# A change to a kernel

A Trainium2 kernel in Tile. Each change is traced through the code before it is run; then its result is given, and at the end why.

## The inputs

From the reference program:

~~~python
D_MODEL = 1024
BATCH = 1
SEQ = 512
DEPTH = 1
D_BRANCH = 512
N_BRANCHES = 3
EPS = 1e-6
GMLP_CHUNK = 128
GMLP_GROUPS = 4
GMLP_GDIM = D_BRANCH // GMLP_GROUPS
GLA_HEADS = 4
GLA_DK = D_BRANCH // 2 // GLA_HEADS
GLA_DV = D_BRANCH // GLA_HEADS
GLA_GATE_RANK = 16
GLA_GATE_TAU = 16.0
GLA_CHUNK = 64
DSA_HEADS = 4
DSA_HDIM = D_BRANCH // DSA_HEADS
DSA_IDX_HEADS = 4
DSA_IDX_DIM = 64
DSA_QBLOCK = 128
DSA_TOPK_MAX = 256
N_BUCKETS = 32
MAX_DISTANCE = 128
N_GROUPS = 4
EXPERTS_PER_GROUP = 4
N_EXPERTS = N_GROUPS * EXPERTS_PER_GROUP
D_EXPERT = 256
TOPK_IN_GROUP = 2
IN_SIZES = (
    D_BRANCH, D_BRANCH,
    GLA_HEADS * GLA_DK, GLA_HEADS * GLA_DK,
    GLA_HEADS * GLA_DV, GLA_HEADS * GLA_DV,
    GLA_GATE_RANK,
    DSA_HEADS * DSA_HDIM, DSA_HEADS * DSA_HDIM, DSA_HEADS * DSA_HDIM,
    DSA_IDX_HEADS * DSA_IDX_DIM, DSA_IDX_DIM, DSA_IDX_HEADS,
    N_BRANCHES * D_MODEL,
)
N_IN = sum(IN_SIZES)
N_META = 16
BLOCK_Q = 128
META_PAD = BLOCK_Q - N_META
def setup_inputs(seed=0):
    out = dict(first_inputs(seed))
    for name, value in second_inputs(seed + 1).items():
        if name != "x":
            out[name + "_2"] = value
    return out
def setup_inputs(seed=0):
    import zlib
    import numpy as np
    out = dict(_drawn_inputs(seed))
    spreads = {}
    factors = {'gmlp_ln_g': 4.503,
     'gmlp_ln_b': 22.964,
     'gmlp_b_s': 2.959,
     'gla_b_gate': 6.052,
     'gla_norm_g': 3.163,
     'dsa_qnorm_g': 8.0,
     'dsa_knorm_g': 8.0,
     'b_branch_gate': 4.775,
     'b_group': 51.369,
     'b_router': 44.499,
     'b_forget_2': 4.888,
     'g_ffn2_post_2': 3.684,
     'rel_bias': 4.629}
    for name, (base, spread) in spreads.items():
        noise = np.random.default_rng([zlib.crc32(name.encode()), seed]).standard_normal(out[name].shape)
        drawn = base * np.exp(spread * noise) if base else spread * noise
        out[name] = __import__('jax').numpy.asarray(drawn.astype(out[name].dtype))
    for name, factor in factors.items():
        out[name] = (out[name] * factor).astype(out[name].dtype)
    return out
~~~

## The kernel

This version passes the check below. Parts that the changes do not touch are left out, as marked.

~~~python
import math
from contextlib import ExitStack
import numpy as np
import concourse.bass as bass
import concourse.tile as tile
from concourse import mybir
from concourse._compat import with_exitstack
import concourse._compat as _compat
def _quiet(msg, *args, **kwargs):
    pass
_compat.warn_once_per_call_stack = _quiet
try:
    _compat.log.warn_once_per_call_stack = _quiet
    bass.log.warn_once_per_call_stack = _quiet
except Exception:
    pass
F32 = mybir.dt.float32
F32R = mybir.dt.float32r
I32 = mybir.dt.int32
AF = mybir.ActivationFunctionType
OP = mybir.AluOpType
AX = mybir.AxisListType
S = 512
D = 1024
KT = 8
EPS = 1e-6
NMETA = 16
L2 = S + NMETA
FF = 2816
FT = FF // 128
VEC = {}
def _vec_layout():
    pos = 0
    for name, n in (
        ("c", 8), ("b_mod", 48), ("g_norm1", 8), ("g_norm2", 8), ("gla_norm_g", 1),
# ... lines 36 to 38 left out
    ):
        VEC[name] = (pos, n)
        pos += n
    return pos
NVEC = _vec_layout()
def _fm(w):
    k, n = w.shape
    return w.reshape(k // 128, 128, n // 128, 128).transpose(2, 1, 0, 3).reshape(n // 128, 128, k)
def _tm(w):
    k = w.shape[0]
    return w.reshape(k // 256, 2, 128, 512).transpose(0, 2, 1, 3).reshape(k // 256, 128, 1024)
def _t5_buckets(n):
    d = np.arange(n)
    large = 16 + (np.log(np.maximum(d, 16).astype(np.float32) / np.float32(16))
                  / np.float32(math.log(8.0)) * np.float32(16)).astype(np.int32)
    return np.where(d < 16, d, np.minimum(large, 31))
def _prep(inp):
    f = {k: np.asarray(v) for k, v in inp.items()}
    o = {}
    x = f["x"][0]
    o["xT"] = np.ascontiguousarray(x.T.reshape(KT, 128, S).transpose(1, 0, 2))
    vec = np.zeros((128, NVEC), np.float32)
    for name, (p, n) in VEC.items():
        vec[:, p:p + n] = f[name].reshape(n, 128).T
    o["vec"] = vec
    wm = f["w_mod"][0].reshape(8, 128, 6, 1024)
    o["wmod"] = np.ascontiguousarray(wm.transpose(2, 0, 1, 3))
    w = f["w_in"][0]
    au, av, gq, gk, gv, gr, ga, dq, dk, dv, diq, dik, diw, gates = np.split(
        w, np.cumsum([512, 512, 256, 256, 512, 512, 16, 512, 512, 512, 256, 64, 4])[:].tolist(), axis=1)
    misc = np.zeros((D, 128), np.float32)
    misc[:, 0:64] = dik
    misc[:, 64:80] = ga
    misc[:, 96:100] = diw
    parts = [_fm(np.concatenate([diq, misc, dq, dk], 1)), _tm(dv),
             _fm(np.concatenate([gq, gk, gr], 1)), _tm(gv),
             _fm(au), _tm(av)]
    br = f["w_branch"][0]
    for n in range(3):
        b = br[n].reshape(4, 128, 4, 2, 128).transpose(2, 1, 3, 0, 4).reshape(4, 128, 1024)
        g = _fm(gates[:, n * 1024:(n + 1) * 1024])
# ... lines 80 to 86 stand in the diff
    o["gmlp_b_s"] = f["gmlp_b_s"][0].reshape(1, 512)
    g2 = np.zeros((16, 512), np.float32)
    g2[:, :256] = f["gla_w_gate2"][0]
    o["gla_w2"] = g2[:, :256].copy()
    o["gla_b_gate"] = f["gla_b_gate"]
    o["rel_bias"] = f["rel_bias"]
    bk = _t5_buckets(256)
    e = np.zeros((32, 384), np.float32)
    for u in range(383):
# ... lines 96 to 106 stand in the diff
    for i in (1, 2):
        w = f[f"w_ffn{i}_in_2"][0].reshape(8, 128, 2, FT, 128)
        o[f"wf{i}"] = np.ascontiguousarray(w.transpose(3, 2, 1, 0, 4).reshape(2 * FT, 128, 1024))
        w = f[f"w_ffn{i}_out_2"][0]
        o[f"wo{i}"] = np.ascontiguousarray(
            w.reshape(FT, 128, 8, 128).transpose(2, 1, 0, 3).reshape(8, 128, FF))
    q, k, v, fg, cb, cc, ci, ga, gc = np.split(
        f["w_in_2"][0], np.cumsum([512, 512, 512, 8, 512, 512, 512, 1024]).tolist(), axis=1)
    fp = np.zeros((D, 128), np.float32)
    fp[:, :8] = fg
    parts = [_fm(fp), _fm(q), _fm(k), _tm(v)]
    cc, ci, cb = _fm(cc), _fm(ci), _fm(cb)
    for j in range(4):
        parts += [cc[j:j + 1], ci[j:j + 1], cb[j:j + 1]]
    for b, g in ((f["w_conv_branch_2"][0], gc), (f["w_attn_branch_2"][0], ga)):
        b = b.reshape(4, 128, 4, 2, 128).transpose(2, 1, 3, 0, 4).reshape(4, 128, 1024)
        g = _fm(g)
        for j in range(4):
            parts.append(b[j:j + 1])
            parts.append(g[2 * j:2 * j + 2])
    parts.append(_fm(f["w_out_2"][0]))
    o["wb"] = np.concatenate(parts, 0)
    o["meta"] = np.ascontiguousarray(f["meta_tokens_2"].T.reshape(8, 128, NMETA).transpose(1, 0, 2))
    o["b_forget"] = f["b_forget_2"].reshape(8, 1)
# ... lines 131 to 137 stand in the diff
    cm[:, 2, :] = (p[None, :] >= p[:, None])
    cm[:, 3, :] = np.where(p[None, :] <= p[:, None], 0.0, -1e30)
    lv = np.zeros((128, 8, 128), np.float32)
    for i in range(7):
        h = 64 >> i
        s, t = p[:, None] // h, p[None, :] // h
        lv[:, i, :] = ((s % 2 == 0) & (t == s + 1))
    lv[p, 7, p] = 1
    return cm, lv
NEG = -3.0e38
TAKEN = -3.4e38
@with_exitstack
def kernel_body(ctx: ExitStack, tc: tile.TileContext, A, out, dbg=None):
    nc = tc.nc
    ve, sc, te, gp, sy = nc.vector, nc.scalar, nc.tensor, nc.gpsimd, nc.sync
    cst = ctx.enter_context(tc.tile_pool(name="cst", bufs=1))
    wst = ctx.enter_context(tc.tile_pool(name="wst", bufs=3))
    psp = ctx.enter_context(tc.tile_pool(name="psp", bufs=4, space=bass.MemoryType.PSUM))
    drp = ctx.enter_context(tc.tile_pool(name="drp", bufs=1, space=bass.MemoryType.DRAM))
    def acc():
        return psp.tile([128, 512], F32, tag="acc", name="acc")
    def aux():
        return psp.tile([128, 512], F32, tag="aux", name="aux", bufs=3)
    def dump(name, ap):
        if dbg is not None and name in dbg:
            sy.dma_start(dbg[name], ap)
    vec = cst.tile([128, NVEC], F32, name="vec")
    sy.dma_start(vec, A["vec"])
# ... lines 166 to 174 stand in the diff
    ve.memset(ones_h, 1.0 / 128)
    ones_1 = cst.tile([128, 128], F32, name="ones_1")
    ve.memset(ones_1, 1.0)
    def wload(src, n=1024):
        raw = wst.tile([128, 1024], F32, tag="raw", name="raw", bufs=4)
        sy.dma_start(raw[:, :n], src)
        hi = wst.tile([128, 1024], F32R, tag="whi", name="whi")
        sc.activation(hi[:, :n], raw[:, :n], AF.Copy)
        lo = wst.tile([128, 1024], F32R, tag="wlo", name="wlo")
        ve.tensor_tensor(lo[:, :n], raw[:, :n], hi[:, :n].bitcast(F32), OP.subtract)
        return hi, lo
    def split(hi, lo, src):
        sc.activation(hi, src, AF.Copy)
        ve.tensor_tensor(lo, src, hi.bitcast(F32), OP.subtract)
    def mm3(ps, wh, wl, xh, xl, first, last):
        te.matmul(ps, wh, xh, start=first, stop=False)
        te.matmul(ps, wh, xl, start=False, stop=False)
        te.matmul(ps, wl, xh, start=False, stop=last)
    def lin_fm(src, xh, xl, k0=0, kt=KT):
        wh, wl = wload(src)
        ps = acc()
        for k in range(kt):
            c = slice((k0 + k) * 128, (k0 + k + 1) * 128)
            mm3(ps, wh[:, c], wl[:, c], xh[:, k, :], xl[:, k, :], k == 0, k == kt - 1)
        return ps
    def lin_tm(srcs, xh, xl):
        pss = [acc() for _ in range(4)]
        n = 2 * len(srcs)
        for i, src in enumerate(srcs):
            wh, wl = wload(src)
            for j in range(2):
                k = 2 * i + j
                c = slice(j * 512, (j + 1) * 512)
                for t in range(4):
                    r = slice(t * 128, (t + 1) * 128)
                    te.matmul(pss[t], xh[:, k, r], wh[:, c], start=k == 0, stop=False)
                    te.matmul(pss[t], xl[:, k, r], wh[:, c], start=False, stop=False)
                    te.matmul(pss[t], xh[:, k, r], wl[:, c], start=False, stop=k == n - 1)
        return pss
    wa = A["wa"]
    wpos = [0]
    def wnext(n=1, arr=None):
        arr = wa if arr is None else arr
        p = wpos[0]
        wpos[0] += n
        return arr[p] if n == 1 else [arr[p + i] for i in range(n)]
    res = ctx.enter_context(tc.tile_pool(name="res", bufs=1))
    wk = ctx.enter_context(tc.tile_pool(name="wk", bufs=7))
    b1x = ExitStack()
    b1 = b1x.enter_context(tc.tile_pool(name="b1", bufs=1))
    def rtile(name):
        return res.tile([128, KT, L2], F32, name=name, tag="x")[:, :, NMETA:]
    def w(n=512):
        return wk.tile([128, L2], F32, tag="w", name="w")[:, :n]
    def small(n, tag, bufs=2):
        return wk.tile([128, n], F32, tag=tag, name=tag, bufs=bufs)
    def s8(name, dt=F32):
        return b1.tile([128, 4, 512], dt, tag="s8", name=name, bufs=10)
    cact = cst.tile([128, 8], F32, name="cact")
    sc.activation(cact, V("c", 0, 8), AF.Tanh, scale=0.5)
# ... lines 235 to 242 stand in the diff
            if k == 0:
# ... lines 244 to 253 stand in the diff
        x = small(32, "rq_x")[:, :n]
        t = small(32, "rq_t")[:, :n]
        ve.tensor_scalar(x, st, eps, None, OP.add)
        ve.tensor_scalar(t.bitcast(I32), x.bitcast(I32), 1, None, OP.logical_shift_right)
        ve.tensor_scalar(dst.bitcast(I32), t.bitcast(I32), -1.0, float(0x5F3759DF), OP.mult, OP.add)
        for _ in range(3):
            ve.tensor_tensor(t, dst, dst, OP.mult)
            ve.scalar_tensor_tensor(t, t, -0.5, x, OP.mult, OP.mult)
            ve.scalar_tensor_tensor(dst, t, 1.5, dst, OP.add, OP.mult)
    def sq_sum(st, src, col, first, last):
        sq = w()
        sc.activation(sq, src, AF.Square)
        for t in range(4):
            te.matmul(st[:, t:t + 1], sq[:, t * 128:(t + 1) * 128], col, start=first and t == 0,
                      stop=last and t == 3)
    def spread(cols):
        dg = w()
        for t in range(4):
            ve.tensor_scalar(dg[:, t * 128:(t + 1) * 128], ident, cols[:, t:t + 1], None, OP.mult)
        ps = aux()
        te.matmul(ps, ones_1, dg, start=True, stop=True)
        return ps
    def stat():
        return psp.tile([128, 16], F32, tag="st", name="st", bufs=1)
    hh = b1.tile([128, KT, S], F32R, name="hh", tag="hh")
    hl = b1.tile([128, KT, S], F32R, name="hl", tag="hl")
    def mod_norm(xt, hh, hl, g, sh, scl, each=None):
        st = stat()
        for k in range(KT):
            sq_sum(st, xt[:, k, :], ones_d, k == 0, k == KT - 1)
        rc = small(16, "rc")
        rsqrt_cols(rc[:, 0:4], st[:, 0:4], 4)
        rs = spread(rc)
        av = cst.tile([128, 8], F32, name="av" + g)
        ve.scalar_tensor_tensor(av, mod[:, scl * 8:scl * 8 + 8], 1.0, V(g, 0, 8), OP.add, OP.mult)
        for k in range(KT):
            xn = w()
            ve.tensor_tensor(xn, xt[:, k, :], rs, OP.mult)
            ve.tensor_scalar(xn, xn, av[:, k:k + 1], mod[:, sh * 8 + k:sh * 8 + k + 1], OP.mult, OP.add)
# ... lines 293 to 300 stand in the diff
    for i in range(3):
        ps = lin_fm(wnext(), hh, hl)
        sc.activation(dx[:, i, :], ps, AF.Copy)
    ve.tensor_copy(ik[0:64, :], misc[0:64, :])
    sy.dma_start(ik[64:128, :], misc[0:64, :])
    iw = b1.tile([128, 4, 4], F32, name="iw")
    pw = aux()
    for t in range(4):
        te.matmul(pw[:, t * 4:t * 4 + 4], misc[96:100, t * 128:(t + 1) * 128], ident[96:100, 96:100],
                  start=True, stop=True)
    ve.tensor_copy(iw, pw[:, :16].rearrange("p (a b) -> p a b", a=4))
    gw2 = cst.tile([128, 256], F32, name="gw2")
    sy.dma_start(gw2[64:80, :], A["gla_w2"])
    gbg = cst.tile([128, 256], F32, name="gbg")
    sy.dma_start(gbg, A["gla_b_gate"].to_broadcast([128, 256]))
    lgate = b1.tile([128, 4, 256], F32, tag="t4b", name="lgate")
    for t in range(4):
        pz = aux()
        te.matmul(pz[:, :256], misc[64:80, t * 128:(t + 1) * 128], gw2[64:80, :], start=True, stop=True)
        ve.tensor_tensor(lgate[:, t, :], pz[:, :256], gbg, OP.add)
    rb = cst.tile([32, 4], F32, name="rb")
    sy.dma_start(rb, A["rel_bias"])
    bkt = w()
    sy.dma_start(bkt[0:32, 0:384], A["bucket"])
    pl = aux()
    te.matmul(pl[0:4, :384], rb, bkt[0:32, 0:384], start=True, stop=True)
    line = w()
    ve.tensor_copy(line[0:4, 0:384], pl[0:4, :384])
    linedr = drp.tile([4, 384], F32, name="linedr")
    sy.dma_start(linedr, line[0:4, 0:384])
    dtp = b1.tile([128, 4, 256], F32, tag="t4a", name="dtp")
    for h in range(4):
        hank = w()
        sy.dma_start(hank[:, 0:256], bass.AP(tensor=linedr.tensor, offset=linedr.offset + h * 384,
                                             ap=[[1, 128], [1, 256]]))
        pd = aux()
        te.matmul(pd[:, :256], anti, hank[:, 0:256], start=True, stop=True)
        ve.tensor_copy(dtp[:, h, :], pd[:, :256])
    masks = [caus]
    for i in range(1, 4):
        n = (i + 1) * 128
        score = b1.tile([128, 512], F32, tag="mk", name="score", bufs=3)
        for h in range(4):
            b = 64 * (h % 2)
            pr = aux()
            te.matmul(pr[:, :n], iq[b:b + 64, h // 2, i * 128:n], ik[b:b + 64, :n], start=True, stop=True)
# ... lines 347 to 353 left out
        gp.affine_select(out=score[:, i * 128:n], in_=score[:, i * 128:n], compare_op=OP.is_ge,
                         fill=NEG, base=0, pattern=[[-1, 128]], channel_multiplier=1)
        m8 = small(8, "m8")
        for _ in range(16):
# ... lines 358 to 362 left out
    for gn in ("dsa_qnorm_g", "dsa_knorm_g"):
        q8 = s8("q8")
        qk.append(q8)
        st = stat()
# ... lines 367 to 377 left out
    for t, ps in enumerate(lin_tm(wnext(4), hh, hl)):
        sc.activation(dv[:, t, :], ps, AF.Copy)
    ych, ycl = s8("ych", F32R), s8("ycl", F32R)
    for i in range(4):
        n = (i + 1) * 128
        py = aux()
        for h in range(4):
            pl = aux()
            te.matmul(pl[:, :n], q8[:, h, i * 128:n], k8[:, h, :n], start=True, stop=True)
            lg = w()
# ... lines 388 to 396 left out
            pt = aux()
# ... lines 398 to 410 left out
        sc.activation(t, t, AF.Tanh, scale=math.sqrt(2.0 / math.pi))
# ... lines 412 to 419 left out
    for t, ps in enumerate(lin_tm(wnext(4), hh, hl)):
# ... lines 421 to 439 left out
        ps = aux()
# ... lines 441 to 450 left out
    merged = rtile("merged")
    def branch(n, yh, yl, fin=None):
        for j in range(4):
            bh, bl = wload(wnext())
            for i in range(2):
                m = 2 * j + i
                pg = lin_fm(wnext(), hh, hl)
                th = w()
# ... lines 459 to 471 left out
    lvf = wst.tile([128, 1024], F32, tag="raw", name="lvf", bufs=4)
# ... lines 473 to 476 left out
        ps = lin_fm(wnext(), hh, hl)
        sc.activation(gqk[:, i, :], ps, AF.Copy, scale=0.125 if i < 2 else 1.0)
    sr = s8("sr")
    for i in range(4):
        ps = lin_fm(wnext(), hh, hl)
        th = w()
        sc.activation(th, ps, AF.Tanh, scale=0.5)
        ve.scalar_tensor_tensor(sr[:, i, :], th, 1.0, ps, OP.add, OP.mult)
    gv = s8("gv")
    for t, ps in enumerate(lin_tm(wnext(4), hh, hl)):
# ... lines 487 to 497 left out
        sc.activation(na, na, AF.Ln, bias=1.0)
        ve.tensor_tensor(z, m, na, OP.subtract)
    for ti in range(2):
        ps = aux()
# ... lines 502 to 510 left out
    for ti in range(2):
        q, k, b = gqk[:, ti, :], gqk[:, 2 + ti, :], bcum[:, ti, :]
        e = w()
        sc.activation(e, b, AF.Exp, scale=T16)
# ... lines 515 to 521 left out
        sc.activation(d, d, AF.Exp, scale=T16)
        ve.tensor_tensor(d, d, k, OP.mult)
        ps = aux()
# ... lines 525 to 527 left out
        for lev in range(8):
# ... lines 529 to 541 left out
            for hd in range(2):
                r = slice(64 * hd, 64 * hd + 64)
                ps = aux()
                for c in range(4):
                    cc = slice(c * 128, (c + 1) * 128)
                    te.matmul(ps[:, cc], zk[r, cc], zq[r, cc], start=True, stop=True)
                ve.copy_predicated(am[:, 2 * ti + hd, :].rearrange("p (c t) -> p c t", c=4),
                                   lv[:, lev, None, :].to_broadcast([128, 4, 128]),
                                   ps.rearrange("p (c t) -> p c t", c=4))
    states = [None]
    for c in range(3):
        ps = aux()
        for hd in range(4):
            te.matmul(ps[64 * (hd % 2):64 * (hd % 2) + 64, (hd // 2) * 128:(hd // 2 + 1) * 128],
                      kt[:, c, hd * 64:(hd + 1) * 64], gv[:, c, hd * 128:(hd + 1) * 128],
                      start=True, stop=True)
        sn = b1.tile([128, 2, 128], F32, name="state", tag="state", bufs=3)
        if c == 0:
            ve.tensor_copy(sn, ps[:, :256].rearrange("p (a d) -> p a d", a=2))
        else:
            for ti in range(2):
                ve.scalar_tensor_tensor(sn[:, ti, :], states[c][:, ti, :], eb[:, ti, c:c + 1],
                                        ps[:, ti * 128:(ti + 1) * 128], OP.mult, OP.add)
        states.append(sn)
    ybh, ybl = s8("ybh", F32R), s8("ybl", F32R)
    gng = cst.tile([128, 1], F32, name="gng")
    ve.tensor_scalar(gng, V("gla_norm_g"), 0.5, None, OP.mult)
    for hd in range(4):
        ps = aux()
        r = slice(64 * (hd % 2), 64 * (hd % 2) + 64)
        for c in range(4):
            cc = slice(c * 128, (c + 1) * 128)
            te.matmul(ps[:, cc], gv[:, c, hd * 128:(hd + 1) * 128], am[:, hd, cc], start=True, stop=c == 0)
            if c:
                te.matmul(ps[:, cc], states[c][r, hd // 2, :], qh[r, hd // 2, cc], start=False, stop=True)
        st = stat()
        sq_sum(st, ps, ones_h, True, True)
        o = w()
        ve.scalar_tensor_tensor(o, ps, gng, sr[:, hd, :], OP.mult, OP.mult)
        rc = small(16, "rc")
        rsqrt_cols(rc[:, 0:4], st[:, 0:4], 4)
        rs = spread(rc)
        ve.tensor_tensor(o, o, rs, OP.mult)
# ... lines 585 to 703 stand in the diff
    def lin2(ws, xh, xl, n, wsl=None, m=128):
        hs = [(0, 264), (264, 528)] if n == L2 else [(0, n)]
        pss = [acc() for _ in hs]
        nk = sum(k for _, k in ws)
        k0 = 0
        for src, kn in ws:
            wh, wl = wload(src, kn * 128)
            for k in range(kn):
                c = slice(k * 128, k * 128 + m)
                f, l = k0 + k == 0, k0 + k == nk - 1
                for ps, (a, b) in zip(pss, hs):
                    mm3(ps[0:m, 0:b - a], wh[:, c], wl[:, c], xh[:, k0 + k, a:b], xl[:, k0 + k, a:b], f, l)
            k0 += kn
        return list(zip(pss, hs))
    def sq2(st, src, first, last, n):
        sq = w(n)
        sc.activation(sq, src, AF.Square)
        ts = tiles2 if n == L2 else tiles2[:4]
        for t, (a, b) in enumerate(ts):
            te.matmul(st[:, t:t + 1], sq[:, a:b], ones_d, start=first and t == 0,
                      stop=last and t == len(ts) - 1)
    def spread2(st, n, eps=EPS):
        c = 5 if n == L2 else 4
        rc = small(16, "rc")
        rsqrt_cols(rc[:, 0:c], st[:, 0:c], c, eps)
        dg = w(n)
        for t, (a, b) in enumerate(tiles2[:c]):
            if t < 4:
                ve.tensor_scalar(dg[:, a:b], ident, rc[:, t:t + 1], None, OP.mult)
            else:
                ve.tensor_scalar(dg[:, 512:528], ident[:, 112:128], rc[:, t:t + 1], None, OP.mult)
        out = []
        for a, b in ([(0, 264), (264, 528)] if n == L2 else [(0, n)]):
            ps = aux()
            te.matmul(ps[:, 0:b - a], ones_1, dg[:, a:b], start=True, stop=True)
            out.append((ps, (a, b)))
        return out
    def pre_norm(h, g, uh, ul, n):
        st = stat()
        for k in range(KT):
            sq2(st, h[:, k, :], k == 0, k == KT - 1, n)
        rs = spread2(st, n)
        for k in range(KT):
            t = w(n)
            for ps, (a, b) in rs:
                ve.scalar_tensor_tensor(t[:, a:b], h[:, k, a:b], V(g, k), ps[:, 0:b - a], OP.mult, OP.mult)
# ... lines 750 to 757 left out
    def ffn(i, h, n):
        gh = cst.tile([128, 8], F32, name=f"gh{i}")
        ve.tensor_scalar(gh, V(f"g_ffn{i}_post_2", 0, 8), 0.5, None, OP.mult)
        with tc.tile_pool(name=f"ffn{i}", bufs=1) as fp:
# ... lines 762 to 764 left out
            ah = fp.tile([128, FT, n], F32R, name="fah")
            al = fp.tile([128, FT, n], F32R, name="fal")
# ... lines 767 to 776 left out
            st = stat()
# ... lines 778 to 787 left out
    with tc.tile_pool(name="at", bufs=1) as at:
# ... lines 789 to 795 left out
        for ps, (a, b) in lin2([(wnext(1, wb), 8)], uh, ul, L2, m=8):
# ... lines 797 to 815 left out
        pss = [acc() for _ in range(4)] + [aux()]
        toks = [(16, 144), (144, 272), (272, 400), (400, 528), (0, 16)]
        for i, src in enumerate(wnext(4, wb)):
            wh, wl = wload(src)
# ... lines 820 to 827 left out
        for t, (ps, (a, b)) in enumerate(zip(pss, toks)):
# ... lines 829 to 831 left out
        for h in range(8):
            r = slice(64 * (h % 2), 64 * (h % 2) + 64)
            se = at.tile([8, 128], F32, name="se2", tag="se2", bufs=2)
# ... lines 835 to 840 left out
            py = psp.tile([128, 512], F32, tag="st", name="py", bufs=1)
            for i in range(4):
                n = NMETA + (i + 1) * 128
                qi = q8[r, h // 2, i * 128:(i + 1) * 128]
                lg = w(L2)
# ... lines 846 to 856 left out
                pt = aux()
# ... lines 858 to 889 left out
        for n, (xh, xl) in enumerate(((ch, cl), (yh, yl))):
            for j in range(4):
                bh, bl = wload(wnext(1, wb))
                for i in range(2):
                    m = 2 * j + i
                    (pg_, _), = lin2([(wnext(1, wb), 8)], rh, rl, S)
                    th = w()
# ... lines 897 to 906 left out
        mh = at.tile([128, KT, S], F32R, name="mh2", tag="uh")
        ml = at.tile([128, KT, S], F32R, name="ml2", tag="ul")
# ... lines 909 to 911 left out
        st = stat()
# ... lines 913 to 937 left out
~~~

## The check

Each version is built for the chip and then run in the instruction-level simulator with its race detector on. The run must end, and the outputs must be finite and agree with the reference within bounds. A version can fail by a data race, a semaphore race, a deadlock, NaN or inf, wrong values, a read of memory that it has not written, or a refusal by the build. The simulator fills memory that was never written with NaN and refuses most reads of bytes that still belong to an earlier tile. Tile gives a tile its slot at its first write; tiles of one tag take their slots in the order in which the code first writes them, while other ready work may be reordered; a deadlock over slots is found when the kernel is built.

## Change 1, to the kernel above

~~~diff
--- before.py
+++ after.py
@@ -80,7 +80,10 @@
         for j in range(4):
             parts.append(b[j:j + 1])
             parts.append(g[2 * j:2 * j + 2])
-    parts.append(_fm(f["w_out"][0]))
+    parts += [_tm(f["w_out"][0][:, :512]), _tm(f["w_out"][0][:, 512:])]
+    o["xtok"] = x
+    o["g2row"] = f["g_norm2"].reshape(1, 1024)
+    o["bmod_row"] = f["b_mod"].reshape(6, 1024)
     o["wa"] = np.concatenate(parts, 0)
     o["gmlp_ln"] = np.concatenate([f["gmlp_ln_g"], f["gmlp_ln_b"]], 0)
     o["gmlp_wsT"] = np.ascontiguousarray(f["gmlp_w_s"][0].transpose(2, 0, 1))
@@ -96,11 +99,10 @@
         e[bk[max(255 - u, 0)], u] += 1.0
         e[31, u] -= 1.0
     o["bucket"] = e
-    we = np.stack([f["w_exp_gate"][0], f["w_exp_up"][0]], 1)
-    we = we.reshape(16, 2, 8, 128, 2, 128).transpose(0, 4, 1, 3, 2, 5)
-    o["we"] = np.ascontiguousarray(we.reshape(64, 128, 1024))
-    wd = f["w_exp_down"][0].reshape(4, 4, 2, 128, 8, 128)
-    o["wd"] = np.ascontiguousarray(wd.transpose(0, 4, 3, 1, 2, 5).reshape(32, 128, 1024))
+    gu = np.concatenate([f["w_exp_gate"][0], f["w_exp_up"][0]], 2)
+    gu = gu.reshape(16, 4, 2, 128, 512).transpose(0, 1, 3, 2, 4).reshape(16, 4, 128, 1024)
+    wd = f["w_exp_down"][0].reshape(16, 2, 128, 1024)
+    o["we"] = np.ascontiguousarray(np.concatenate([gu, wd], 1).reshape(96, 128, 1024))
     wr = np.concatenate([f["w_group"][0], f["w_router"][0]], 1)
     o["wr"] = np.ascontiguousarray(wr.reshape(8, 128, 20).transpose(1, 0, 2))
     o["br"] = np.concatenate([f["b_group"], f["b_router"]], 1)
@@ -131,7 +133,8 @@
     o["cm"], o["lv"] = _consts()
     return o
 def _consts():
-    cm = np.zeros((128, 4, 128), np.float32)
+    cm = np.zeros((128, 5, 128), np.float32)
+    cm[:, 4, 0:4] = np.arange(4)
     p = np.arange(128)
     cm[p, 0, p] = 1.0
     cm[p, 1, 127 - p] = 1.0
@@ -166,9 +169,12 @@
     def V(name, i=0, n=1):
         p = VEC[name][0]
         return vec[:, p + i:p + i + n]
-    cm = cst.tile([128, 4, 128], F32, name="cm")
+    cm = cst.tile([128, 5, 128], F32, name="cm")
     sy.dma_start(cm, A["cm"])
     ident, anti, upper, caus = (cm[:, i, :] for i in range(4))
+    io4 = cm[:, 4, 0:4]
+    before = cst.tile([128, 128], F32, name="before")
+    ve.tensor_tensor(before, upper, ident, OP.subtract)
     ones_d = cst.tile([128, 1], F32, name="ones_d")
     ve.memset(ones_d, 1.0 / D)
     ones_h = cst.tile([128, 1], F32, name="ones_h")
@@ -235,8 +241,8 @@
     ve.scalar_tensor_tensor(cact, cact, 1.0, V("c", 0, 8), OP.add, OP.mult)
     ve.tensor_scalar(cact, cact, 0.5, None, OP.mult)
     mod = cst.tile([128, 48], F32, name="mod")
-    def modulation(i):
-        macc = b1.tile([128, 1024], F32, tag="t4a", name="macc")
+    def modulation(pool, i, row=None):
+        macc = pool.tile([128, 1024], F32, tag="t4a", name="macc")
         for k in range(8):
             raw = wst.tile([128, 1024], F32, tag="raw", name="raw", bufs=4)
             sy.dma_start(raw, A["wmod"][i, k])
@@ -244,10 +250,17 @@
                 ve.tensor_scalar(macc, raw, cact[:, k:k + 1], None, OP.mult)
             else:
                 ve.scalar_tensor_tensor(macc, raw, cact[:, k:k + 1], macc, OP.mult, OP.add)
-        ps = aux()
-        for j in range(8):
-            te.matmul(ps[:, j:j + 1], macc[:, j * 128:(j + 1) * 128], ones_1[:, 0:1], start=True, stop=True)
-        ve.tensor_tensor(mod[:, i * 8:(i + 1) * 8], ps[:, :8], V("b_mod", i * 8, 8), OP.add)
+        if row is None:
+            ps = aux()
+            for j in range(8):
+                te.matmul(ps[:, j:j + 1], macc[:, j * 128:(j + 1) * 128], ones_1[:, 0:1], start=True, stop=True)
+            ve.tensor_tensor(mod[:, i * 8:(i + 1) * 8], ps[:, :8], V("b_mod", i * 8, 8), OP.add)
+        else:
+            sy.dma_start(row, A["bmod_row"][i:i + 1, :].to_broadcast([128, 1024]))
+            for n in range(2):
+                ps = aux()
+                te.matmul(ps, ones_1, macc[:, n * 512:(n + 1) * 512], start=True, stop=True)
+                ve.tensor_tensor(row[:, n * 512:(n + 1) * 512], row[:, n * 512:(n + 1) * 512], ps, OP.add)
     xt = rtile("xt")
     sy.dma_start(xt, A["xT"])
     def rsqrt_cols(dst, st, n, eps=EPS):
@@ -293,8 +306,8 @@
             split(hh[:, k, :], hl[:, k, :], xn)
             if each:
                 each(k, xn)
-    modulation(1)
-    modulation(0)
+    modulation(b1, 1)
+    modulation(b1, 0)
     mod_norm(xt, hh, hl, "g_norm1", 0, 1)
     dx = s8("dx")
     iq, misc, ik = dx[:, 0:2, :], dx[:, 2, :], dx[:, 3, :]
@@ -585,119 +598,299 @@
         split(ybh[:, hd, :], ybl[:, hd, :], o)
     branch(1, ybh, ybl)
     branch(2, ych, ycl)
-    mh = b1.tile([128, KT, S], F32R, name="mh", tag="hh")
-    ml = b1.tile([128, KT, S], F32R, name="ml", tag="hl")
+    b1x.close()
+    SLOTS = 640 + 256
+    disp = drp.tile([SLOTS, 1028], F32, name="disp")
+    outr = drp.tile([SLOTS, 1024], F32, name="outr")
+    mox = ExitStack()
+    mo = mox.enter_context(tc.tile_pool(name="mo", bufs=1))
+    def hrow():
+        return mo.tile([128, 1028], F32, tag="ht", name="ht", bufs=4)
+    def jx(name, dt=F32R):
+        return mo.tile([128, KT, 128], dt, tag="jx", name=name, bufs=8)
+    def row4(name):
+        return mo.tile([128, 1024], F32, tag="row", name=name, bufs=4)
+    def wload_mo(src):
+        raw = wst.tile([128, 1024], F32, tag="raw", name="raw", bufs=4)
+        sy.dma_start(raw, src)
+        hi = mo.tile([128, 1024], F32R, tag="wh", name="mwh", bufs=10)
+        sc.activation(hi, raw, AF.Copy)
+        lo = mo.tile([128, 1024], F32R, tag="wh", name="mwl", bufs=10)
+        ve.tensor_tensor(lo, raw, hi.bitcast(F32), OP.subtract)
+        return hi, lo
+    zero = hrow()
+    gp.memset(zero, 0.0)
+    for j in range(SLOTS // 128):
+        sy.dma_start(disp[j * 128:(j + 1) * 128, :], zero)
+    gt1, sc2, sh2, gt2 = (row4(n) for n in ("gt1", "sc2", "sh2", "gt2"))
+    for i, r in ((2, gt1), (4, sc2), (3, sh2), (5, gt2)):
+        modulation(mo, i, r)
+    g2r = hrow()
+    sy.dma_start(g2r[:, 0:1024], A["g2row"].to_broadcast([128, 1024]))
+    ve.scalar_tensor_tensor(sc2, sc2, 1.0, g2r[:, 0:1024], OP.add, OP.mult)
+    wr = mo.tile([128, KT, 20], F32, name="wr")
+    sy.dma_start(wr, A["wr"])
+    br = mo.tile([128, 20], F32, name="br")
+    sy.dma_start(br, A["br"].to_broadcast([128, 20]))
+    mhs, mls = [jx(f"mh{t}") for t in range(4)], [jx(f"ml{t}") for t in range(4)]
     for k in range(KT):
-        sc.activation(mh[:, k, :], merged[:, k, :], AF.Copy, scale=0.5)
-        ve.scalar_tensor_tensor(ml[:, k, :], merged[:, k, :], 0.5, mh[:, k, :].bitcast(F32), OP.mult, OP.subtract)
-    modulation(2)
+        for t in range(4):
+            m = merged[:, k, t * 128:(t + 1) * 128]
+            sc.activation(mhs[t][:, k, :], m, AF.Copy, scale=0.5)
+            ve.scalar_tensor_tensor(mls[t][:, k, :], m, 0.5, mhs[t][:, k, :].bitcast(F32), OP.mult, OP.subtract)
+    x1t = mo.tile([128, 4, 1024], F32, name="x1t")
+    lg = mo.tile([128, 4, 20], F32, name="rlg")
+    ssum = mo.tile([128, 4, 2], F32, name="ssum")
+    rc4 = mo.tile([128, 4], F32, name="rc4")
+    hts = []
+    def x1_half(t, n, ps):
+        c = slice(n * 512, (n + 1) * 512)
+        a = w()
+        ve.tensor_tensor(a, ps, gt1[:, c], OP.mult)
+        ve.tensor_tensor(x1t[:, t, c], x1t[:, t, c], a, OP.add)
+        a = w()
+        sc.activation(a, x1t[:, t, c], AF.Square, scale=1.0 / 32, accum_out=ssum[:, t, n:n + 1])
+    for t in range(4):
+        sy.dma_start(x1t[:, t, :], A["xtok"][t * 128:(t + 1) * 128, :])
+    pss = [acc() for _ in range(4)]
+    for i, src in enumerate(wnext(4)):
+        wh, wl = wload_mo(src)
+        for j in range(2):
+            k = 2 * i + j
+            c = slice(j * 512, (j + 1) * 512)
+            for t in range(4):
+                te.matmul(pss[t], mhs[t][:, k, :], wh[:, c], start=k == 0, stop=False)
+                te.matmul(pss[t], mls[t][:, k, :], wh[:, c], start=False, stop=False)
+                te.matmul(pss[t], mhs[t][:, k, :], wl[:, c], start=False, stop=k == 7)
+    for t in range(4):
+        x1_half(t, 0, pss[t])
+    ws = [wload_mo(src) for src in wnext(4)]
+    for t in range(4):
+        ps = acc()
+        for i, (wh, wl) in enumerate(ws):
+            for j in range(2):
+                k = 2 * i + j
+                c = slice(j * 512, (j + 1) * 512)
+                te.matmul(ps, mhs[t][:, k, :], wh[:, c], start=k == 0, stop=False)
+                te.matmul(ps, mls[t][:, k, :], wh[:, c], start=False, stop=False)
+                te.matmul(ps, mhs[t][:, k, :], wl[:, c], start=False, stop=k == 7)
+        x1_half(t, 1, ps)
+        ve.tensor_tensor(ssum[:, t, 0:1], ssum[:, t, 0:1], ssum[:, t, 1:2], OP.add)
+        rsqrt_cols(rc4[:, t:t + 1], ssum[:, t, 0:1], 1)
+        ht = hrow()
+        hts.append(ht)
+        ve.scalar_tensor_tensor(ht[:, 0:1024], x1t[:, t, :], rc4[:, t:t + 1], sc2, OP.mult, OP.mult)
+        ve.tensor_tensor(ht[:, 0:1024], ht[:, 0:1024], sh2, OP.add)
+        prt = psp.tile([128, 20], F32, tag="st", name="prt", bufs=1)
+        for n in range(2):
+            pt = aux()
+            for j in range(4):
+                te.transpose(pt[:, j * 128:(j + 1) * 128], ht[:, n * 512 + j * 128:n * 512 + (j + 1) * 128], ident)
+            hT = w()
+            sc.activation(hT, pt, AF.Copy)
+            for j in range(4):
+                k = 4 * n + j
+                te.matmul(prt, hT[:, j * 128:(j + 1) * 128], wr[:, k, :], start=k == 0, stop=k == 7)
+        ve.tensor_tensor(lg[:, t, :], prt, br, OP.add)
+    def mt(name, *shape):
+        return mo.tile([128, *shape], F32, name=name)
+    def first_of(v, name, a=4):
+        m = mt(name + "m", a, 1)
+        ve.tensor_reduce(m, v, AX.X, OP.max)
+        eq, oh, tk = mt(name + "e", a, 4), mt(name + "o", a, 4), mt(name + "t", a, 1)
+        ve.tensor_tensor(eq, v, m.to_broadcast([128, a, 4]), OP.is_equal)
+        ve.tensor_copy(oh[:, :, 0:1], eq[:, :, 0:1])
+        prev = eq[:, :, 0:1]
+        for j in range(1, 4):
+            ve.tensor_tensor(oh[:, :, j:j + 1], eq[:, :, j:j + 1], prev, OP.is_gt)
+            if j < 3:
+                ve.tensor_tensor(tk, prev, eq[:, :, j:j + 1], OP.max)
+                prev = tk
+        return m, oh
+    gl_ = lg[:, :, 0:4]
+    gm, goh = first_of(gl_, "g")
+    pcnt, ppos = aux(), aux()
+    for t in range(4):
+        te.matmul(pcnt[:, 0:4], ones_1, goh[:, t, :], start=t == 0, stop=t == 3)
+    for t in range(4):
+        for u in range(t + 1):
+            te.matmul(ppos[:, t * 4:t * 4 + 4], ones_1 if u < t else before, goh[:, u, :],
+                      start=u == 0, stop=u == t)
+    cnt, pos = mt("cnt", 1, 4), mt("pos", 4, 4)
+    ve.tensor_copy(cnt[:, 0, :], pcnt[:, 0:4])
+    ve.tensor_copy(pos, ppos[:, 0:16].rearrange("p (t g) -> p t g", t=4))
+    _, moh = first_of(cnt, "c", 1)
+    moh, cnt = moh[:, 0, :], cnt[:, 0, :]
+    tab = mt("tab", 8)
+    t4 = mt("t4", 4)
+    def dot4(dst, a, b):
+        ve.tensor_tensor(t4, a, b, OP.mult)
+        ve.tensor_reduce(dst, t4, AX.X, OP.add)
+    gidx = mt("gidx", 1)
+    dot4(gidx, moh, io4)
+    notm, cap, base, over, nov, ob, osl = (mt(n, 4) for n in ("notm", "cap", "base", "over", "nov", "ob", "osl"))
+    ve.tensor_scalar(notm, moh, -1.0, 1.0, OP.mult, OP.add)
+    ve.tensor_scalar(cap, moh, 128.0, 128.0, OP.mult, OP.add)
+    ve.tensor_scalar(t4, io4, gidx, None, OP.is_gt)
+    ve.tensor_tensor(t4, io4, t4, OP.subtract)
+    ve.tensor_scalar(t4, t4, 128.0, 256.0, OP.mult, OP.add)
+    ve.tensor_tensor(base, t4, notm, OP.mult)
+    ve.tensor_tensor(over, cnt, cap, OP.subtract)
+    ve.tensor_scalar(nov, over, 0.0, None, OP.is_gt)
+    ve.tensor_scalar(t4, over, 128.0, None, OP.is_gt)
+    ve.tensor_tensor(nov, nov, t4, OP.add)
+    novm = mt("novm", 1)
+    dot4(novm, nov, moh)
+    oth, inc = mt("oth", 4), mt("inc", 4)
+    ve.tensor_tensor(oth, nov, notm, OP.mult)
+    ve.tensor_copy(inc[:, 0:1], novm)
+    for j in range(1, 4):
+        ve.tensor_tensor(inc[:, j:j + 1], inc[:, j - 1:j], oth[:, j - 1:j], OP.add)
+    ve.tensor_tensor(ob, inc, notm, OP.mult)
+    ve.tensor_scalar(osl, ob, 128.0, 640.0, OP.mult, OP.add)
+    ve.tensor_tensor(osl, osl, cap, OP.subtract)
+    ve.tensor_copy(tab[:, 0:1], gidx)
+    ve.tensor_scalar(tab[:, 1:4], io4[:, 0:3], gidx, None, OP.is_ge)
+    ve.tensor_tensor(tab[:, 1:4], tab[:, 1:4], io4[:, 0:3], OP.add)
+    end = mt("end", 4)
+    ve.tensor_tensor(end, ob, nov, OP.add)
+    for j in range(2):
+        s1 = mt(f"ov{j}", 4)
+        ve.tensor_scalar(s1, ob, float(j), None, OP.is_le)
+        ve.scalar_tensor_tensor(s1, end, float(j), s1, OP.is_gt, OP.mult)
+        dot4(tab[:, 4 + j:5 + j], s1, io4)
+    ve.tensor_scalar(tab[:, 0:6], tab[:, 0:6], 24.0, None, OP.mult)
+    ve.tensor_reduce(tab[:, 6:7], nov, AX.X, OP.add)
+    tabi = mo.tile([128, 8], I32, name="tabi")
+    ve.tensor_copy(tabi[:, 0:7], tab[:, 0:7])
+    lt, df = mt("lt", 4, 4), mt("df", 4)
+    b44 = lambda v: v[:, None, :].to_broadcast([128, 4, 4])
+    ve.tensor_tensor(df, base, osl, OP.subtract)
+    ve.tensor_tensor(lt, pos, b44(cap), OP.is_lt)
+    ve.tensor_tensor(lt, lt, b44(df), OP.mult)
+    ve.tensor_tensor(lt, lt, b44(osl), OP.add)
+    ve.tensor_tensor(lt, lt, pos, OP.add)
+    ve.tensor_tensor(lt, lt, goh, OP.mult)
+    plc = mt("plc", 4)
+    ve.tensor_reduce(plc, lt, AX.X, OP.add)
+    plci = mo.tile([128, 4], I32, name="plci")
+    ve.tensor_copy(plci, plc)
+    ge = mt("ge", 4, 4)
+    ve.tensor_tensor(ge, gl_, gm.to_broadcast([128, 4, 4]), OP.subtract)
+    sc.activation(ge, ge, AF.Exp)
+    pg = mt("pg", 4, 1)
+    ve.tensor_reduce(pg, ge, AX.X, OP.add)
+    ve.reciprocal(pg, pg)
+    sl4 = mt("sl4", 4, 4, 4)
+    el = lg[:, :, 4:20].rearrange("p t (g e) -> p t g e", g=4)
+    ve.tensor_tensor(sl4, el, goh[:, :, :, None].to_broadcast([128, 4, 4, 4]), OP.mult)
+    sel = mt("sel", 4, 4)
+    ve.tensor_reduce(sel, sl4.rearrange("p t g e -> p t e g"), AX.X, OP.add)
+    m1, o1 = first_of(sel, "a")
+    ve.scalar_tensor_tensor(sel, o1, -3.0e38, sel, OP.mult, OP.add)
+    m2, o2 = first_of(sel, "b")
+    w2, w1 = mt("w2", 4, 1), mt("w1", 4, 1)
+    ve.tensor_tensor(w2, m2, m1, OP.subtract)
+    sc.activation(w2, w2, AF.Exp)
+    ve.tensor_scalar(w1, w2, 1.0, None, OP.add)
+    ve.reciprocal(w1, w1)
+    ve.scalar_tensor_tensor(w1, w1, 0.5, pg, OP.mult, OP.mult)
+    ve.tensor_tensor(w2, w2, w1, OP.mult)
+    ve.tensor_tensor(o1, o1, w1.to_broadcast([128, 4, 4]), OP.mult)
+    ve.tensor_tensor(o2, o2, w2.to_broadcast([128, 4, 4]), OP.mult)
+    sct = []
+    for t in range(4):
+        ve.tensor_tensor(hts[t][:, 1024:1028], o1[:, t, :], o2[:, t, :], OP.add)
+        sct.append(gp.indirect_dma_start(
+            out=disp, out_offset=bass.IndirectOffsetOnAxis(ap=plci[:, t:t + 1], axis=0),
+            in_=hts[t], in_offset=None))
+        for u in range(t):
+            tc.declare_no_dep(sct[t].ins, sct[u].ins, reason="places are distinct")
+    WHY = "the index of a group times its pieces, from a one-hot row"
+    SPE = [mybir.EngineType.SP]
+    def group_of(col):
+        return nc.values_load(tabi[0:1, col:col + 1], engines=SPE, min_val=0, max_val=72,
+                              skip_runtime_bounds_check_because=WHY)
+    def load_tile(r0):
+        xj = hrow()
+        sy.dma_start(xj, disp[r0:r0 + 128, :])
+        cb = mo.tile([128, 4], F32, tag="cb", name="cb", bufs=5)
+        ve.tensor_copy(cb, xj[:, 1024:1028])
+        xh, xl = jx("xh"), jx("xl")
+        for n in range(2):
+            pt = aux()
+            for j in range(4):
+                te.transpose(pt[:, j * 128:(j + 1) * 128], xj[:, n * 512 + j * 128:n * 512 + (j + 1) * 128], ident)
+            split(xh[:, 4 * n:4 * n + 4, :], xl[:, 4 * n:4 * n + 4, :], pt.rearrange("p (k t) -> p k t", k=4))
+        return xh, xl, cb
+    def group(col, r0s):
+        g = group_of(col)
+        def piece(e, i):
+            return A["we"][bass.ds(g + (e * 6 + i), 1)].rearrange("o p c -> (o p) c")
+        tiles = [load_tile(r0) for r0 in r0s]
+        pos_ = [[acc(), acc()] for _ in r0s]
+        pend = None
+        for e in range(4):
+            gus = [wload_mo(piece(e, i)) for i in range(4)]
+            dns = [wload(piece(e, 4 + i)) for i in range(2)]
+            for ti, (xh, xl, cb) in enumerate(tiles):
+                pg_ = aux()
+                for i, (wh, wl) in enumerate(gus):
+                    for j in range(2):
+                        k = 2 * i + j
+                        c = slice(j * 512, (j + 1) * 512)
+                        te.matmul(pg_, xh[:, k, :], wh[:, c], start=k == 0, stop=False)
+                        te.matmul(pg_, xl[:, k, :], wh[:, c], start=False, stop=False)
+                        te.matmul(pg_, xh[:, k, :], wl[:, c], start=False, stop=k == 7)
+                a = w(256)
+                sc.activation(a, pg_[:, 0:256], AF.Tanh, scale=0.5)
+                ve.scalar_tensor_tensor(a, a, 1.0, pg_[:, 0:256], OP.add, OP.mult)
+                ve.scalar_tensor_tensor(a, a, cb[:, e:e + 1], pg_[:, 256:512], OP.mult, OP.mult)
+                if pend:
+                    pend()
+                def down(e=e, ti=ti, a=a, dns=dns):
+                    pt = psp.tile([128, 256], F32, tag="st", name="pat", bufs=1)
+                    for j in range(2):
+                        te.transpose(pt[:, j * 128:(j + 1) * 128], a[:, j * 128:(j + 1) * 128], ident)
+                    ah = mo.tile([128, 2, 128], F32R, tag="ah", name="eah", bufs=2)
+                    al = mo.tile([128, 2, 128], F32R, tag="al", name="eal", bufs=2)
+                    split(ah, al, pt.rearrange("p (k t) -> p k t", k=2))
+                    for k, (wh, wl) in enumerate(dns):
+                        for n in range(2):
+                            c = slice(n * 512, (n + 1) * 512)
+                            f, l = e == 0 and k == 0, e == 3 and k == 1
+                            te.matmul(pos_[ti][n], ah[:, k, :], wh[:, c], start=f, stop=False)
+                            te.matmul(pos_[ti][n], al[:, k, :], wh[:, c], start=False, stop=False)
+                            te.matmul(pos_[ti][n], ah[:, k, :], wl[:, c], start=False, stop=l)
+                pend = down
+        pend()
+        for ti, r0 in enumerate(r0s):
+            ot = hrow()
+            for n in range(2):
+                sc.activation(ot[:, n * 512:(n + 1) * 512], pos_[ti][n], AF.Copy)
+            sy.dma_start(outr[r0:r0 + 128, :], ot[:, 0:1024])
+    nover = nc.values_load(tabi[0:1, 6:7], min_val=0, max_val=2,
+                           skip_runtime_bounds_check_because="at most two tiles can remain")
+    for j in range(2):
+        with tc.If(nover > j):
+            group(4 + j, [640 + 128 * j])
+    group(0, [0, 128])
+    for r in range(3):
+        group(1 + r, [256 + 128 * r])
     hres = res.tile([128, KT, L2], F32, name="hres", tag="x")
     x1 = hres[:, :, NMETA:]
-    for m in range(KT):
-        xr = w()
-        sy.dma_start(xr, A["xT"][:, m, :])
-        ps = lin_fm(wnext(), mh, ml)
-        ve.scalar_tensor_tensor(x1[:, m, :], ps, mod[:, 16 + m:17 + m], xr, OP.mult, OP.add)
-    modulation(3)
-    modulation(4)
-    modulation(5)
-    b1x.close()
-    dump("x1", x1)
-    with tc.tile_pool(name="mo", bufs=1) as mo:
-        h2h = mo.tile([128, KT, S], F32R, name="h2h")
-        h2l = mo.tile([128, KT, S], F32R, name="h2l")
-        wr = mo.tile([128, KT, 20], F32, name="wr")
-        sy.dma_start(wr, A["wr"])
-        br = mo.tile([128, 20], F32, name="br")
-        sy.dma_start(br, A["br"].to_broadcast([128, 20]))
-        prt = psp.tile([128, 4, 20], F32, tag="st", name="prt", bufs=1)
-        def router(k, h):
-            for t in range(4):
-                te.matmul(prt[:, t, :], h[:, t * 128:(t + 1) * 128], wr[:, k, :],
-                          start=k == 0 and t == 0, stop=k == KT - 1 and t == 3)
-        mod_norm(x1, h2h, h2l, "g_norm2", 3, 4, router)
-        def mt(name, *shape):
-            return mo.tile([128, *shape], F32, name=name)
-        lg = mt("rlg", 4, 20)
-        ve.tensor_tensor(lg, prt, br[:, None, :].to_broadcast([128, 4, 20]), OP.add)
-        def first_of(v, name):
-            m = mt(name + "m", 4, 1)
-            ve.tensor_reduce(m, v, AX.X, OP.max)
-            eq, oh, tk = mt(name + "e", 4, 4), mt(name + "o", 4, 4), mt(name + "t", 4, 1)
-            ve.tensor_tensor(eq, v, m.to_broadcast([128, 4, 4]), OP.is_equal)
-            ve.tensor_copy(oh[:, :, 0:1], eq[:, :, 0:1])
-            prev = eq[:, :, 0:1]
-            for j in range(1, 4):
-                ve.tensor_tensor(oh[:, :, j:j + 1], eq[:, :, j:j + 1], prev, OP.is_gt)
-                if j < 3:
-                    ve.tensor_tensor(tk, prev, eq[:, :, j:j + 1], OP.max)
-                    prev = tk
-            return m, oh
-        gl_ = lg[:, :, 0:4]
-        gm, goh = first_of(gl_, "g")
-        ge = mt("ge", 4, 4)
-        ve.tensor_tensor(ge, gl_, gm.to_broadcast([128, 4, 4]), OP.subtract)
-        sc.activation(ge, ge, AF.Exp)
-        pg = mt("pg", 4, 1)
-        ve.tensor_reduce(pg, ge, AX.X, OP.add)
-        ve.reciprocal(pg, pg)
-        sl4 = mt("sl4", 4, 4, 4)
-        el = lg[:, :, 4:20].rearrange("p t (g e) -> p t g e", g=4)
-        ve.tensor_tensor(sl4, el, goh[:, :, :, None].to_broadcast([128, 4, 4, 4]), OP.mult)
-        sel = mt("sel", 4, 4)
-        ve.tensor_reduce(sel, sl4.rearrange("p t g e -> p t e g"), AX.X, OP.add)
-        m1, o1 = first_of(sel, "a")
-        ve.scalar_tensor_tensor(sel, o1, -3.0e38, sel, OP.mult, OP.add)
-        m2, o2 = first_of(sel, "b")
-        w2, w1 = mt("w2", 4, 1), mt("w1", 4, 1)
-        ve.tensor_tensor(w2, m2, m1, OP.subtract)
-        sc.activation(w2, w2, AF.Exp)
-        ve.tensor_scalar(w1, w2, 1.0, None, OP.add)
-        ve.reciprocal(w1, w1)
-        ve.tensor_tensor(w1, w1, pg, OP.mult)
-        ve.tensor_tensor(w2, w2, w1, OP.mult)
-        ve.tensor_tensor(o1, o1, w1.to_broadcast([128, 4, 4]), OP.mult)
-        ve.tensor_tensor(o2, o2, w2.to_broadcast([128, 4, 4]), OP.mult)
-        ve.tensor_tensor(o1, o1, o2, OP.add)
-        comb = mt("comb", 4, 4, 4)
-        ve.tensor_tensor(comb, o1[:, :, None, :].to_broadcast([128, 4, 4, 4]),
-                         goh[:, :, :, None].to_broadcast([128, 4, 4, 4]), OP.mult)
-        pc = aux()
-        for t in range(4):
-            te.transpose(pc[0:16, t * 128:(t + 1) * 128], comb[:, t].rearrange("p g e -> p (g e)"), ident)
-        cT = mo.tile([16, 512], F32, name="cT")
-        ve.tensor_copy(cT, pc[0:16, :])
-        y = mo.tile([128, KT, S], F32, name="moey")
-        for g in range(4):
-            ah = mo.tile([128, KT, S], F32R, name="ah", tag="ah")
-            al = mo.tile([128, KT, S], F32R, name="al", tag="al")
-            for e in range(4):
-                x = g * 4 + e
-                se = mo.tile([16, 128], F32, name="se", tag="se", bufs=2)
-                ve.tensor_copy(se, ident[0:16, x:x + 1].to_broadcast([16, 128]))
-                pcb = aux()
-                te.matmul(pcb, se, cT, start=True, stop=True)
-                cb = mo.tile([128, 512], F32, name="cb", tag="cb", bufs=2)
-                sc.activation(cb, pcb, AF.Copy, scale=0.5)
-                for hf in range(2):
-                    pgt = lin_fm(A["we"][x * 4 + hf * 2], h2h, h2l)
-                    pup = lin_fm(A["we"][x * 4 + hf * 2 + 1], h2h, h2l)
-                    th = w()
-                    sc.activation(th, pgt, AF.Tanh, scale=0.5)
-                    ve.scalar_tensor_tensor(th, th, 1.0, pgt, OP.add, OP.mult)
-                    ve.tensor_tensor(th, th, pup, OP.mult)
-                    ve.tensor_tensor(th, th, cb, OP.mult)
-                    split(ah[:, 2 * e + hf, :], al[:, 2 * e + hf, :], th)
-            for m in range(KT):
-                ps = lin_fm(A["wd"][g * 8 + m], ah, al)
-                if g == 0:
-                    sc.activation(y[:, m, :], ps, AF.Copy)
-                elif g < 3:
-                    ve.tensor_tensor(y[:, m, :], y[:, m, :], ps, OP.add)
-                else:
-                    ve.tensor_tensor(y[:, m, :], y[:, m, :], ps, OP.add)
-                    ve.scalar_tensor_tensor(x1[:, m, :], y[:, m, :], mod[:, 40 + m:41 + m], x1[:, m, :],
-                                            OP.mult, OP.add)
+    for t in range(4):
+        yt = hrow()
+        gp.indirect_dma_start(out=yt[:, 0:1024], out_offset=None, in_=outr,
+                              in_offset=bass.IndirectOffsetOnAxis(ap=plci[:, t:t + 1], axis=0))
+        ve.tensor_tensor(yt[:, 0:1024], yt[:, 0:1024], gt2, OP.mult)
+        ve.tensor_tensor(yt[:, 0:1024], yt[:, 0:1024], x1t[:, t, :], OP.add)
+        for n in range(2):
+            pt = aux()
+            for j in range(4):
+                te.transpose(pt[:, j * 128:(j + 1) * 128], yt[:, n * 512 + j * 128:n * 512 + (j + 1) * 128], ident)
+            sc.activation(x1[:, 4 * n:4 * n + 4, t * 128:(t + 1) * 128], pt.rearrange("p (k t) -> p k t", k=4), AF.Copy)
+    mox.close()
     dump("x2", x1)
     sy.dma_start(hres[:, :, 0:NMETA], A["meta"])
     tiles2 = [(0, 128), (128, 256), (256, 384), (384, 512), (400, 528)]
~~~

### Trace

1. The hunks, in order.
- `_prep`: `w_out` becomes two `_tm` blocks (8 pieces, as before); new `xtok`, `g2row`, `bmod_row`.
- `we` becomes 96 pieces [128, 1024], 6 per expert; `wd` is folded in.
- `cm` grows to 5 planes; plane 4 holds 0..3.
- New `io4` and `before = upper - ident`.
- `modulation` takes a pool and an optional `row`; tags `t4a`, `raw`, `aux`.
- Two calls pass `b1`.
- The MoE block: `b1x.close()` moves up; DRAM `disp`, `outr` with 896 rows; pool `mo` with tags `ht` (4), `jx` (8), `row` (4), `wh` (10), `cb`, `ah`, `al`; PSUM `acc`, `aux`, `st`; indirect scatter and gather; two `tc.If` blocks; a register-offset DMA.

2. Layouts. `gu.reshape(16, 4, 2, 128, 512).transpose(0, 1, 3, 2, 4)` puts k = 2i + j at piece i, columns j*512; gate is 0:256 and up is 256:512, as `pg_` is read. `wd` pieces 4, 5 are the two k blocks. A group is 24 pieces; the last index is 72 + 18 + 5 = 95. The factor 0.5 moves from `cb` into `w1`. `Square, scale=1/32` gives x²/1024. `before[s, t]` is 1 for s < t, so `ppos` is an exclusive count. All match.

3. Space of `mo`, per partition: `ht` 4 × about 4.1 KiB, `jx` 32, `row` 16, `wh` 40, `t4a` 4, `x1t` 16, `ah`/`al` 4, small tiles a few KiB: about 133 KiB. `wst` adds 40, `res` 16.5, `wk` about 15, `cst` about 6, giving about 210 KiB if every pool is counted at once. In bytes: `ht` 4 × 4128 = 16512, `jx` 32768, `row` 16384, `wh` 40960, `t4a` 4096, `x1t` 16384, `ah`/`al` 4096, `wr` 640, `lg` 320, `sl4` 256, about 50 small tiles at 32 to 96 bytes. `wst` 40960, `res` 16896, `wk` 14784 + 448, the printed tiles of `cst` about 2560 + 512 + 512 + 2048 + 1000, about 6630. Total about 214900.

4. That sum exceeds the 208 KiB (212992 bytes) that the Trainium skill, SBUF — State Buffer, gives as approximately usable. The passing code is the yardstick: `ffn1` holds `fah` and `fal` at 22 × 528 × 4 = 46464 each, with further tiles in lines left out; `b1` holds `s8` 81920, `hh`/`hl` 32768, `t4a`/`t4b` 8192, `mk` 6144, `state` 3072: 132096 plus unseen tiles such as `lv`. The new `mo` is about 2 KiB above that visible part, with 1 KiB more in `cst`. The visible passing total is already about 210800 before `lv` and others. The limit cannot be fixed closely enough; refusal for space stays possible, not shown.

5. Tag `ht`, 4 slots. Writes: `zero`, `g2r`, `hts[0..3]`. `zero` is freed after 7 DMAs, `g2r` after the `sc2` update; `hts[2]`, `hts[3]` take those slots. The scatters free all four before `xj`. No cycle.

6. Tag `jx`: 8 tiles `mhs`/`mls` fill 8 slots and end with the last `w_out` matmul; groups need at most 4. Tag `wh`: `ws` holds 8 of 10; `gus` 8 of 10, freed by gate matmuls. Tags `whi`/`wlo` (3): `dns` of e = 0 holds 2; e = 1 takes the third, and its second waits on `down(0)`. `down(0, last ti)` is traced after the gate matmuls of e = 1, which need only `gus(1)`, loaded earlier in the text. Could the waiting ScalarE copy block the `split` in `down`? The slot is given at first write and other ready work may pass, so `down(0)` proceeds; with two tiles `down(0,0)` and `down(0,1)` both precede the release. The wait resolves.

7. PSUM `acc`: `group(0, [0, 128])` holds 4 of 4 banks, one per accumulation, `start=f` once. `ppos`: group t starts at `u == 0` after group t−1 has ended; bits are cleared, data stays. `pat` [128, 256] fits the `st` bank.

8. Placement. Most-loaded group has `cap` 256, `base` 0; others `cap` 128, bases 256, 384, 512. Counts 300/100/60/52: `over` 44, `nov` 1, `ob` 0, rows 640..683. Counts 200/180/100/32: second group `over` 52, `ob` 0. Can three overflow tiles arise? Three non-top groups above 128 need the top as large: 4 × 129 > 512. Top above 256 with two others above 128: 257 + 258 > 512. Top above 384 gives 2 with no other over. At most 2; the last row is 895, places distinct.

9. Scatter. `hts[t][:, 1024:1028]` is written before its scatter; `declare_no_dep` drops only scatter-to-scatter edges, whose rows differ. The zero fill of `disp` keeps its edges, so unused rows read 0 and give finite output.

10. Gather from `outr`. `outr` is never zero-filled; rows 640..895 are written only inside `tc.If`. `plci` points there only when `nov` is set, and then `nover > j` runs that tile. Rows 0..639 are written by the four unconditional groups. The rows indexed are all written; the operand `in_=outr` names the whole tensor, and how the simulator treats unindexed NaN rows is not in the printed lines.

11. `tab[:, 7]` is unwritten; only 0:7 is copied and read. `tab[:, 0:6]` is written in columns 0, 1:4, 4, 5. `ssum` columns are written by `accum_out` before the add. `mod` columns 16..47 are no longer written, and the printed readers are removed.

12. Tag `x`, 1 slot: `hres` is first written after `merged` is last read by the `mhs` split. The residual comes from `xtok`.

13. Operands. Gate ops take one PSUM tensor each; `split` reads `pt` with one PSUM input. Indirect DMAs and `memset` on GpSimd touch SBUF and DRAM only. `first_of(cnt, "c", 1)` shapes are [128, 1, 4].

14. Forecast. No fault is certain from the printed lines. The possible ones rank: space refusal at build (steps 3, 4), then the gather of partly unwritten `outr`. The riskiest access is that gather, closed by `tc.If(nover > j)` writing every overflow tile that `plci` can name. A pass is forecast.

Verdict before the run: it passes the check (chance of passing: 57 in 100).

### Result

The version was refused by the build.

~~~text
ValueError: Not enough space for pool "b1" with 129.09375 kb per partition, max_allocated=0 in MemoryType.SB. There was 128.15625 kb per partition left
  Pool allocated at kernel.py:230
  line 1127, in kernel: kernel_body(tc, aps, out)
~~~

## Trying a fix

Pool `b1` needs 129.09375 KiB per partition and 128.15625 are left: 960 bytes short. Its own printed tiles did not grow. The change took the room in `cst`, which lives beside it: `cm` grew from 2048 to 2560 bytes and `before` took 512, in all 1024. Both additions serve only the MoE block, after `b1x.close()`, so they belong in `mo`; `cst` then leaves 132256 bytes against 132192. The same slip hides in `mo`. Its printed tiles, rounded to 32 bytes, come to 134400, and 134944 with `before` and `io4`, above 132256. `macc` has its own 4096-byte slot there although the eight `jx` slots are unused during modulation. Sharing `jx` brings `mo` to 130848.

~~~diff
--- before.py
+++ after.py
@@ -170,10 +170,7 @@
         p = VEC[name][0]
         return vec[:, p + i:p + i + n]
-    cm = cst.tile([128, 5, 128], F32, name="cm")
-    sy.dma_start(cm, A["cm"])
+    cm = cst.tile([128, 4, 128], F32, name="cm")
+    sy.dma_start(cm, A["cm"][:, 0:4, :])
     ident, anti, upper, caus = (cm[:, i, :] for i in range(4))
-    io4 = cm[:, 4, 0:4]
-    before = cst.tile([128, 128], F32, name="before")
-    ve.tensor_tensor(before, upper, ident, OP.subtract)
     ones_d = cst.tile([128, 1], F32, name="ones_d")
     ve.memset(ones_d, 1.0 / D)
@@ -243,5 +240,6 @@
     mod = cst.tile([128, 48], F32, name="mod")
     def modulation(pool, i, row=None):
-        macc = pool.tile([128, 1024], F32, tag="t4a", name="macc")
+        macc = pool.tile([128, 1024], F32, tag="t4a" if row is None else "jx", name="macc",
+                         bufs=1 if row is None else 8)
         for k in range(8):
             raw = wst.tile([128, 1024], F32, tag="raw", name="raw", bufs=4)
@@ -633,4 +631,8 @@
     br = mo.tile([128, 20], F32, name="br")
     sy.dma_start(br, A["br"].to_broadcast([128, 20]))
+    io4 = mo.tile([128, 4], F32, name="io4")
+    sy.dma_start(io4, A["cm"][:, 4, 0:4])
+    before = mo.tile([128, 128], F32, name="before")
+    ve.tensor_tensor(before, upper, ident, OP.subtract)
     mhs, mls = [jx(f"mh{t}") for t in range(4)], [jx(f"ml{t}") for t in range(4)]
     for k in range(KT):
~~~

`b1` should fit with 64 bytes to spare and `mo` with 1408, by the printed tiles. Four `macc` tiles precede `mhs` and `mls` in tag `jx`; each is released by its two matmuls, which wait for no later `jx` tile, so no slot cycle arises. The main risk is a fault that the space refusal hid: the register-offset load, the conditional blocks, or the gather from partly unwritten `outr`. Chance of passing: 58 in 100.

The patched version passed the check.

The pass confirms that `b1` and `mo` both fit in the patched version, which was not run on a chip. It cures the fault: `before` and `io4` stay, but now take room in `mo` alone, after `b1` is closed. The `jx` sharing rests on arithmetic, since no run tested it alone. It gives up a separate `macc` slot, so `macc` and `mhs`/`mls` now wait on shared slots. The host array `cm` keeps its fifth plane.

## Why change 1 failed

Pools that are open together share a partition's SBUF, so a pool gets only what the pools entered before it and still open leave. `cst` stays open for the whole kernel, so each byte added there is also taken from `b1`, `mo` and later phases. The earlier kernel was protected by little: by the printed tiles, with the 32-byte `av` tile for `g_norm2` still in `cst`, `b1` fitted with 32 bytes to spare.

On a chip. The build refuses this version, so no program exists and nothing reaches a chip.

The trace in hindsight. Step 4 went wrong. It noted "1 KiB more in `cst`" but charged it only to the phase of `mo`, and closed with "refusal for space stays possible, not shown". It did not ask whether `b1`, with unchanged tiles, still fitted. Its own figures showed the squeeze: 210800 + 1024 = 211824, within about 1,000 bytes of the usable space of about 212,800 before unseen tiles.

The visible `b1` sum of step 4, 132096, left out `iw`, 64 bytes: 132160 against the message's 132192. Only 32 bytes remain for tiles that are not printed, so step 4 was wrong to count `lv` as a further tile of `b1`. Step 3 also gave the small tiles of `wk` 448 bytes; two slots each of `rq_x`, `rq_t`, `rc` and `m8` take 704. In step 3, `mo` plus the others came to about 214900, above the limit used, yet step 14 forecast a pass.

The second suspicion, rows 640..895 of `outr` that may stay unwritten, was not reached in the failing version. The patched version keeps that gather as it was and passed, in line with step 10's point that the rows indexed are all written.

To carry over. When a change adds or enlarges a tile in a pool that stays open beside other pools, redo the SBUF sum for every phase that pool overlaps, including phases whose own pools are unchanged. A sum above the limit should decide the forecast.
